# A change to a kernel

A Trainium2 kernel in raw Bass. Each change is traced through the code before it is run; then its result is given, and at the end why.

## The inputs

From the reference program:

~~~python
D_MODEL = 1024
BATCH = 1
SEQ = 512
DEPTH = 1
N_Q_HEADS = 16
N_KV_HEADS = 4
HEAD_DIM = 64
WINDOW = 128
ATTN_BLOCK = WINDOW
SSD_EXPAND = 2
D_INNER = SSD_EXPAND * D_MODEL
SSD_HEAD_DIM = 64
N_SSD_HEADS = D_INNER // SSD_HEAD_DIM
N_SSD_GROUPS = 4
D_STATE = 128
SSD_CONV = 4
CHUNK = 128
D_FF = 2816
FFN_CONV = 3
EPS = 1e-5
NEG = -1e30
Q_DIM = N_Q_HEADS * HEAD_DIM
KV_DIM = N_KV_HEADS * HEAD_DIM
BC_DIM = N_SSD_GROUPS * D_STATE
XBC_DIM = D_INNER + 2 * BC_DIM
IN_SPLITS = (Q_DIM, KV_DIM, KV_DIM, D_INNER, XBC_DIM, N_SSD_HEADS, D_MODEL, D_MODEL)
IN_DIM = sum(IN_SPLITS)
kernel_name = "hybrid_swa_sink_ssd_convffn"
_drawn_inputs = setup_inputs
def setup_inputs(seed: int = 0) -> dict:
    key = jax.random.key(seed)
    ks = jax.random.split(key, 24)
    f32 = jnp.float32
    nrm = lambda k, shape, scale: jax.random.normal(k, shape, f32) * scale
    dt0 = jnp.exp(jax.random.uniform(ks[9], (DEPTH, N_SSD_HEADS), f32,
                                     jnp.log(0.001), jnp.log(0.1)))
    return {
        "x": nrm(ks[0], (BATCH, SEQ, D_MODEL), 1.0),
        "norm1_w": 1.0 + nrm(ks[1], (DEPTH, D_MODEL), 0.02),
        "w_in": nrm(ks[2], (DEPTH, D_MODEL, IN_DIM), D_MODEL ** -0.5),
        "b_gate": nrm(ks[3], (DEPTH, 2 * D_MODEL), 0.02),
        "attn_sinks": nrm(ks[4], (DEPTH, N_Q_HEADS), 0.5),
        "w_attn_o": nrm(ks[5], (DEPTH, Q_DIM, D_MODEL), Q_DIM ** -0.5),
        "ssd_conv_w": nrm(ks[6], (DEPTH, SSD_CONV, XBC_DIM), SSD_CONV ** -0.5),
        "ssd_conv_b": nrm(ks[7], (DEPTH, XBC_DIM), 0.02),
        "dt_bias": dt0 + jnp.log(-jnp.expm1(-dt0)),
        "a_log": jnp.log(jax.random.uniform(ks[10], (DEPTH, N_SSD_HEADS), f32, 1.0, 16.0)),
        "d_skip": 1.0 + nrm(ks[11], (DEPTH, N_SSD_HEADS), 0.02),
        "ssd_norm_w": 1.0 + nrm(ks[12], (DEPTH, D_INNER), 0.02),
        "w_ssd_o": nrm(ks[13], (DEPTH, D_INNER, D_MODEL), D_INNER ** -0.5),
        "w_out": nrm(ks[14], (DEPTH, D_MODEL, D_MODEL), D_MODEL ** -0.5),
        "norm2_w": 1.0 + nrm(ks[15], (DEPTH, D_MODEL), 0.02),
        "w_up": nrm(ks[16], (DEPTH, D_MODEL, 2 * D_FF), D_MODEL ** -0.5),
        "ffn_conv_w": nrm(ks[17], (DEPTH, FFN_CONV, 2 * D_FF), FFN_CONV ** -0.5),
        "ffn_conv_b": nrm(ks[18], (DEPTH, 2 * D_FF), 0.02),
        "w_down": nrm(ks[19], (DEPTH, D_FF, D_MODEL), D_FF ** -0.5),
        "final_norm_w": 1.0 + nrm(ks[20], (D_MODEL,), 0.02),
    }
def setup_inputs(seed=0):
    import zlib
    import numpy as np
    out = dict(_drawn_inputs(seed))
    spreads = {}
    factors = {'norm1_w': 3.161,
     'b_gate': 8.0,
     'attn_sinks': 28.496,
     'ssd_conv_b': 3.838,
     'd_skip': 62.704,
     'ssd_norm_w': 5.556,
     'norm2_w': 4.27,
     'ffn_conv_b': 4.311,
     'final_norm_w': 8.709}
    for name, (base, spread) in spreads.items():
        noise = np.random.default_rng([zlib.crc32(name.encode()), seed]).standard_normal(out[name].shape)
        drawn = base * np.exp(spread * noise) if base else spread * noise
        out[name] = __import__('jax').numpy.asarray(drawn.astype(out[name].dtype))
    for name, factor in factors.items():
        out[name] = (out[name] * factor).astype(out[name].dtype)
    return out
~~~

## The kernel

This version passes the check below. Parts that the changes do not touch are left out, as marked.

~~~python
import concourse.bass as bass
from concourse import mybir
from contextlib import ExitStack
F32 = mybir.dt.float32
F32R = mybir.dt.float32r
I32 = mybir.dt.int32
ALU = mybir.AluOpType
ACT = mybir.ActivationFunctionType
AX = mybir.AxisListType
P = 128
SEQ, D = 512, 1024
NT = SEQ // P
KT = D // P
HQ, HKV, HD = 16, 4, 64
GQ = HQ // HKV
DI = 2 * D
NH, NG, NS = 32, 4, 128
HG = NH // NG
TG = DI // NG // P
XBC = DI + 2 * NG * NS
FF = 2816
FT = FF // P
EPS = 1e-5
NEG = -1e30
# ... lines 25 to 33 left out
CH = 2048
VW = HKV * HD + NH
CHUNKS = [("vd", 0), ("vd", 1), ("k", 0)] + [("q", i) for i in range(4)]
# ... lines 37 to 43 left out
SO_BANK = (0, 2, 4, 0)
# ... lines 45 to 47 left out
AT = {ch: n for n, ch in enumerate(CHUNKS)}
UP0 = AT[("up", 0)]
UP_LOOP = (1, FT // 2 - 1)
def is_loop(kind, i):
    return kind == "up" and UP_LOOP[0] <= i // 2 < UP_LOOP[1]
def opens_loop(kind, i):
    return kind == "up" and i == 2 * UP_LOOP[0]
FORM_B = ("vd", "out", "down")
DONE = {}
# ... lines 57 to 60 left out
        DONE[_c, _p] = _n
    DONE[_c] = _n
VD_ORDER = ((0, 0), (0, 1), (0, 2), (1, 0), (1, 1), (1, 2), (0, 3), (1, 3))
for _k, _ct in enumerate(VD_ORDER):
    DONE[_ct] = _k + 1
DONE[0], DONE[1] = DONE[0, 3], DONE[1, 3]
# ... lines 67 to 70 left out
    DONE[_c2, _p], DONE[_c3, _p] = DONE[_c2 - 1] + 2 * _p + 1, DONE[_c2 - 1] + 2 * _p + 2
DONE[_c2] = DONE[_c2, 3]
N_ATT = NT * HKV
N_SSD = NG * NT
SLOTS = {"PE": 2, "ACT": 3, "DVE": 3, "POOL": 1}
ATT_STAGES = (
# ... lines 77 to 80 left out
SSD_STAGES = (
# ... lines 82 to 86 left out
RIDES = {}
def ride(engine, slot, what, n):
    RIDES.setdefault((engine, slot), []).append((n, what))
def first_unit(n):
    if n < N_SSD // 2:
        return 2 * AT[("ga", 0)] + 2.125 * n
    return 2 * AT[("xs", 6)] - 1 + 1.875 * (n - N_SSD // 2)
ATT_AT = (-4.5, -3.25, -2, -0.5, 1, 2.75, 4.5, 6.25, 8, 9.75, 11.5, 12.75, 14, 15.25, 16.5, 18)
# ... lines 95 to 118 left out
def rides_at(engine, c, u, slot=0):
    return sorted(RIDES.get((engine, SLOTS[engine] * (2 * c + u) + slot), []),
                  key=lambda r: r[0] if isinstance(r[0], int) else r[0][0] * NT + NT - 1.5)
def att_step(n):
    return 2 * (n // 8) + n % 2, (n % 8) // 2
def hybrid_layer(nc, x, norm1_w, w_in, b_gate, attn_sinks, w_attn_o, ssd_conv_w, ssd_conv_b, dt_bias,
# ... lines 125 to 127 left out
    with ctx:
        base = 16512
        def sb(name, shape, kb, dt=F32):
            return nc.alloc_sbuf_tensor_at(name, shape, dt, offset=base + int(kb * 1024))
# ... lines 132 to 134 left out
        whi = sb("w_hi", [P, 2, CH], 48, F32R)
        wlo = sb("w_lo", [P, 2, CH], 64, F32R)
# ... lines 137 to 148 left out
        xnat = sb("x_nat", [P, NT, D], 112)
        xsc = sb("x_scaled", [P, 2, D], 128)
        junk = sb("junk", [P, D], 136)
# ... lines 152 to 161 left out
        S = sb("scores", [P, 2, GQ, P], 128)
# ... lines 163 to 186 left out
        fnw = sb("final_norm_row", [P, D], 16)
        fo = sb("final_out", [P, NT, D], 80)
        fjunk = sb("f_junk", [P, 512], 28)
# ... lines 190 to 196 left out
        small = sb("small", [P, 512], 197)
# ... lines 198 to 207 left out
        PS = ctx.enter_context(nc.psum_tensor("banks", [P, 8, 512], F32))
        NX = XBC // P
        PARAM_SIZES = (5 * NX, 4 * FT + 32, 4 * FT)
        CW = lambda k, t: cwh[:, k * NX + t:k * NX + t + 1]
        CB = lambda t: cwh[:, 4 * NX + t:4 * NX + t + 1]
        bg0 = 4 * FT
        snw = pcol[:, 1, bg0 + 16:bg0 + 32]
        def FW(k, j, f):
            if j:
                return fwh[:, k, bass.ds(f, 1)]
            return pcol[:, 1 + k // 2, bass.ds((k % 2) * 2 * FT + f, 1)]
        ss, sd, rs = small[:, 0:8], small[:, 8:16], small[:, 16:24]
        mx, m_, nm, rsum, es, den, rden = [small[:, 104 + 8 * k:112 + 8 * k].rearrange("p (b j) -> p b j", b=2)
                                           for k in range(7)]
        snk = small[:, 52:68]
        epsc = small[:, 68:69]
        ddt = small[:, 320:320 + NT * NH].rearrange("p (t h) -> p t h", t=NT)
        fss, fsd, frs = small[:, 80:84], small[:, 84:88], small[:, 88:92]
        gsd, grs = small[:, 172:176], small[:, 176:180]
        fhs, fhb = small[:, 160:164], small[:, 164:168]
        acs = small[:, 192:192 + NT * NH]
        hss, hsd, hrs = small[:, 92:96], small[:, 96:100], small[:, 100:104]
        acs_d = nc.dram_tensor("acs_scratch", [NH, SEQ], F32, kind="Internal").ap()
        mixa_d = nc.dram_tensor("mixa_scratch", [KT, P, SEQ], F32, kind="Internal").ap()
        gs_d = nc.dram_tensor("gs_scratch", [KT, P, SEQ], F32, kind="Internal").ap()
        PARAM_ROWS = [
            (stage[0:96, 0, :], ssd_conv_w[0].rearrange("k (t p) -> (k t) p", p=P)),
            (stage[96:120, 0, :], ssd_conv_b[0].rearrange("(t p) -> t p", p=P)),
# ... lines 236 to 242 left out
            (dskb[:, :], d_skip[0].unsqueeze(0).broadcast_to([P, NH])),
            (snk, attn_sinks[0].unsqueeze(0).broadcast_to([P, HQ])),
        ]
        def sem(name):
            return ctx.enter_context(nc.semaphore(name))
        n1_in, n2_in, n1_spread = sem("norm1_in"), sem("norm2_in"), sem("norm1_spread")
        n1_copy, n1_pad = sem("norm1_copied"), sem("norm1_padded")
        x_in = [sem(f"x_in{t}") for t in range(NT)]
        params_in = sem("params_in")
        w_in_slot = [sem(f"w_loaded{i}") for i in range(2)]
        w_rounded, w_split = sem("w_rounded"), sem("w_split")
        consts = sem("consts")
        pcols_t, pcols = sem("param_transposed"), sem("params_ready")
        gemm_done = sem("gemm_done")
        n_sq, n_sd, n_rs, n_sc, n_tp, n_hi, n_lo = [sem("n_" + s) for s in (
            "squared", "root", "rstd", "scaled", "transposed", "hi", "lo")]
# ... lines 259 to 282 left out
        so_g, so_a, so_hi, so_lo = [sem("so_" + s) for s in ("gated", "added", "hi", "lo")]
        h_in = sem("h_x_in")
        h_add = sem("h_added")
        u_acc, u_tap, u_tanh, u_silu, u_mul, u_hi, u_lo = [sem("up_" + s) for s in (
            "bias", "tap", "tanh", "silu", "mul", "hi", "lo")]
        dn_add = sem("down_added")
        f_sq, f_sd, f_rs, f_pre, f_left, f_right, fnw_in = [sem("final_" + s) for s in (
            "squared", "root", "rstd", "left_weighted", "left_out", "right_out", "row_in")]
        f_st, f_bias = sem("final_stored"), sem("final_first_half")
        win = w_in[0]
        def down_tiles(i):
            sizes = (3, 3, 4, 4, 4, 4)
            kc = i % 6
            return sum(sizes[:kc]), sizes[kc]
        def chunk_dmas(c):
            kind, i = CHUNKS[c]
            slot = raw[:, c % 2, :]
            def cols(w, k0, nk, c0, nc_):
                return w[k0 * P:(k0 + nk) * P, c0:c0 + nc_].rearrange("(t p) n -> p t n", p=P)
            a = slot.rearrange("p (t n) -> p t n", t=KT)
# ... lines 303 to 339 left out
        def tiles_in(c):
            kind, i = CHUNKS[c]
            if kind == "vd":
                return 4, VW
            if kind == "down":
                return down_tiles(i)[1], 512
            return (4, 512) if kind == "out" else (KT, 256)
        def halves(c):
            n, w = tiles_in(c)
            return (0, (n // 2) * w), ((n // 2) * w, n * w)
# ... lines 350 to 355 left out
        def first_pair(it):
            return isinstance(it, int) and it == 0
        def tile_of(buf, f):
            return buf[:, f, :] if isinstance(f, int) else buf[:, bass.ds(f, 1), :].rearrange("p one l -> p (one l)")
        block = ctx.enter_context(nc.Block())
        @block.sync
        def _(eng):
            def load_up(it, j):
                c = UP0 + j
                slot = raw[:, c % 2, :].rearrange("p (t n) -> p t n", t=KT)
                eng.wait_ge(w_split, 4 * it + 2 * (c - 1))
                src = w_up[0][:, bass.ds(256 * it + j * FF, 256)].rearrange("(t p) n -> p t n", p=P)
                eng.dma_start(slot, src).then_inc(w_in_slot[c % 2], 16)
            for c in range(len(CHUNKS)):
                if opens_loop(*CHUNKS[c]):
                    with eng.Fori(*UP_LOOP) as it:
                        for j in range(2):
                            load_up(it, j)
                if is_loop(*CHUNKS[c]):
                    continue
                for t in ((0,), (1, 2, 3))[c] if c < 2 else ():
                    eng.dma_start(xnat[:, t, :], x[0, t * P:(t + 1) * P, :]).then_inc(x_in[t], 16)
                if c >= 2:
                    eng.wait_ge(w_split, 2 * (c - 1))
                for dst, src in chunk_dmas(c):
                    eng.dma_start(dst, src).then_inc(w_in_slot[c % 2], 16)
                if c == 1:
                    for dst, src in PARAM_ROWS:
                        eng.dma_start(dst, src).then_inc(params_in, 16)
                if c == AT[("so", (2, 1))]:
                    eng.wait_ge(gemm_done, DONE[AT[("gs", 3)]])
                    eng.dma_start(h[:, :, :], x[0].rearrange("(t p) n -> p t n", p=P)).then_inc(h_in, 16)
                if c == AT[("out", 3)]:
                    eng.wait_ge(gemm_done, DONE[AT[("so", (3, 1))]])
                    eng.dma_start(n2row[:, :], norm2_w[0].unsqueeze(0).broadcast_to([P, D])).then_inc(n2_in, 16)
                if c == AT[("down", 3)]:
                    eng.wait_ge(gemm_done, DONE[AT[("up", 21)]])
                    eng.dma_start(fnw[:, :], final_norm_w.unsqueeze(0).broadcast_to([P, D])).then_inc(fnw_in, 16)
            for t in range(NT):
                for nh in range(2) if t == NT - 1 else (slice(0, 2),):
                    if t < NT - 1 or nh == 0:
                        eng.wait_ge(f_left, t + 1)
                    if t < NT - 1 or nh == 1:
                        eng.wait_ge(f_right, t + 1)
                    cols = slice(0, D) if t < NT - 1 else slice(nh * 512, nh * 512 + 512)
                    eng.dma_start(out[0, t * P:(t + 1) * P, cols], fo[:, t, cols]).then_inc(f_st, 16)
            eng.wait_ge(f_st, 16 * (NT + 1))
        @block.gpsimd
        def _(eng):
            n = [0]
            def made(ins):
                n[0] += 1
                ins.then_inc(consts, 1)
# ... lines 409 to 473 left out
        def _(eng):
            A = nc.scalar
            def split(c, pairs=0):
                eng.wait_ge(w_in_slot[c % 2], 16 * pairs + loads_before[c])
                if c >= 4:
                    eng.wait_ge(gemm_done, 4 * pairs + DONE[c - 2])
                for lo_, hi_ in halves(c):
                    A.activation(whi[:, c % 2, lo_:hi_], raw[:, c % 2, lo_:hi_], ACT.Copy).then_inc(w_rounded, 1)
            def norm_square(t, k, src, scratch, total, root):
                if k:
                    eng.wait_ge(n_sq, k)
                A.activation(scratch, src[:, t, :], ACT.Square, accum_out=total[:, t:t + 1]).then_inc(n_sq, 1)
                eng.wait_ge(n_sq, k + 1)
                A.activation(root[:, t:t + 1], total[:, t:t + 1], ACT.Sqrt, bias=epsc, scale=1.0 / D).then_inc(n_sd, 1)
            def norm_round(t, k, hi):
                for hf in range(2):
                    eng.wait_ge(n_tp, 2 * k + hf + 1)
                    A.activation(hi[:, hf * KT // 2:(hf + 1) * KT // 2, t * P:(t + 1) * P],
                                 PS[:, 4 + 2 * (t % 2) + hf, :].rearrange("p (k l) -> p k l", l=P),
                                 ACT.Copy).then_inc(n_hi, 1)
            def rides(c, u, slot):
                for n, what in rides_at("ACT", c, u, slot):
# ... lines 496 to 575 left out
                    elif what == "squares":
                        g, cc = n // NT, n % NT
                        eng.wait_ge(d_y, n + 1)
                        A.activation(yo[:, :].rearrange("p (i l) -> p i l", i=TG),
                                     sz[:, TG * g:TG * g + TG, cc * P:(cc + 1) * P], ACT.Square).then_inc(d_sq, 1)
                    elif what == "group_norm":
                        gg, part = n
                        f = TG * gg + part - 1
                        if part == 0:
                            eng.wait_ge(d_sum, gg + 1)
                            if gg:
                                eng.wait_ge(g_w, TG * gg)
                            A.activation(gsd, PS[:, 7, 0:NT], ACT.Sqrt, bias=epsc, scale=1.0 / (TG * P)).then_inc(g_sd, 1)
                        elif part <= TG:
                            eng.wait_ge(g_w, f + 1)
                            A.activation(y_hi[:, f, :], sz[:, f, :], ACT.Copy).then_inc(g_hi, 1)
            def up_unit(it, j, u):
                b = 2 * j + u
                dst = (cacc, ga2)[j][:, u, :]
                eng.wait_ge(gemm_done, 4 * it + DONE[UP0 + j, u])
                if not first_pair(it):
                    eng.wait_ge(u_lo if j else u_mul, 2 * it + (u - 1))
                A.activation(dst, PS[:, b, :], ACT.Identity, bias=FW(3, j, 2 * it + u),
                             scale=FW(2, j, 2 * it + u)).then_inc(u_acc, 1)
                if j:
                    eng.wait_ge(u_tap, 8 * it + 2 * (2 * j + u) + 2)
                    A.activation(cth[:, u, :], ga2[:, u, :], ACT.Tanh).then_inc(u_tanh, 1)
                    eng.wait_ge(u_mul, 2 * it + u + 1)
                    A.activation(tile_of(act_hi, 2 * it + u), ga2[:, u, :], ACT.Copy).then_inc(u_hi, 1)
            eng.dma_start(n1row[N1P:N1P + 1, :], norm1_w[0].unsqueeze(0)).then_inc(n1_in, 16)
            eng.wait_ge(consts, 1)
            A.activation(small[:, 168:169], epsc, ACT.Sqrt).then_inc(n_tab, 1)
            def square_x(t):
                eng.wait_ge(x_in[t], 16)
                norm_square(t, t, xnat, junk[:, :], ss, sd)
            def round_x(t, hf):
                eng.wait_ge(n_tp, 2 * t + hf + 1)
                A.activation(xn_hi[:, hf * KT // 2:(hf + 1) * KT // 2, t * P:(t + 1) * P],
                             PS[:, 4 + 2 * (t % 2) + hf, :].rearrange("p (k l) -> p k l", l=P),
                             ACT.Copy).then_inc(n_hi, 1)
            def round_w(c, hf):
                if hf == 0:
                    eng.wait_ge(w_in_slot[c], loads_before[c])
                lo_, hi_ = halves(c)[hf]
                A.activation(vhi[:, c, lo_:hi_], raw[:, c, lo_:hi_], ACT.Copy).then_inc(w_rounded, 1)
            square_x(0)
            round_w(0, 0)
            round_w(0, 1)
            eng.wait_ge(n_sc, 1)
            A.activation(n1all[:, :], PS[:, 2, :], ACT.Copy).then_inc(n1_copy, 1)
            round_x(0, 0)
            square_x(1)
# ... lines 628 to 639 left out
            for c, (kind, i) in enumerate(CHUNKS):
# ... lines 641 to 650 left out
                for u in range(2):
                    rides(c, u, 0)
                    if kind in ("k", "q"):
                        eng.wait_ge(gemm_done, DONE[c, u])
                        if kind == "k":
                            A.activation(kT[:, u, :], PS[:, u, :], ACT.Copy).then_inc(qk_ready, 1)
                        else:
                            A.activation(qT[:, 2 * i + u, :], PS[:, u, :], ACT.Copy,
                                         scale=HD ** -0.5).then_inc(qk_ready, 1)
                    elif kind in ("bc", "xs"):
                        t = 2 * i + u + (16 if kind == "bc" else 0)
                        eng.wait_ge(gemm_done, DONE[c, u])
                        if k_conv == 0:
                            eng.wait_ge(pcols, 11)
# ... lines 665 to 681 left out
                    elif kind == "ga":
# ... lines 683 to 686 left out
                        A.activation(cth[:, u, :], PS[:, u, :], ACT.Tanh, scale=0.5,
                                     bias=bgh[:, 2 * i + u:2 * i + u + 1]).then_inc(g_tanh, 1)
                    elif kind == "gs":
                        eng.wait_ge(gemm_done, DONE[c, u])
                        eng.wait_ge(z_out, k_z)
                        if i:
                            eng.wait_ge(gs_sp[u], 16 * i)
                        A.activation(cth[:, u, :], PS[:, u, :], ACT.Tanh, scale=0.5,
                                     bias=bgh[:, 8 + 2 * i + u:8 + 2 * i + u + 1]).then_inc(gs_tanh, 1)
                    elif kind == "so" and i[1] == 1:
                        f = 2 * i[0] + u
                        eng.wait_ge(so_a, f + 1)
                        A.activation(mix_hi[:, f, :], cacc[:, u, :], ACT.Copy, scale=0.5).then_inc(so_hi, 1)
                    elif kind == "up":
                        up_unit(i // 2, i % 2, u)
                    if kind not in ("bc", "xs"):
                        rides(c, u, 1)
                    if kind == "vd" and i == 1 and u == 1:
                        eng.wait_ge(params_in, 16 * len(PARAM_ROWS))
                        A.activation(nA[:, :], nA[:, :], ACT.Exp).then_inc(spa, 1)
                        eng.wait_ge(spc, 1)
                        A.activation(sp[0][:, :], sp[0][:, :], ACT.Exp, scale=-1.0).then_inc(spa, 1)
                    rides(c, u, 2)
                if kind == "out" and i == 3:
# ... lines 711 to 720 left out
                if kind == "down" and i == 8:
                    for t in range(NT):
                        eng.wait_ge(dn_add, t + 1)
                        if t:
                            eng.wait_ge(f_sq, t)
                        A.activation(fjunk[:, :], h[:, t, 0:512], ACT.Square, accum_out=fhs[:, t:t + 1]).then_inc(f_sq, 1)
            for t in range(NT):
                eng.wait_ge(dn_add, NT + t + 1)
                if t == 0:
                    eng.wait_ge(f_bias, 1)
                eng.wait_ge(f_sq, NT + t)
                A.activation(fjunk[:, :], h[:, t, 512:D], ACT.Square, accum_out=fss[:, t:t + 1]).then_inc(f_sq, 1)
                eng.wait_ge(f_sq, NT + t + 1)
                A.activation(fsd[:, t:t + 1], fss[:, t:t + 1], ACT.Sqrt, bias=fhb[:, t:t + 1], scale=1.0 / D).then_inc(f_sd, 1)
                eng.wait_ge(f_rs, t + 1)
                eng.wait_ge(f_pre, t + 1)
                A.activation(fo[:, t, 0:512], fo[:, t, 0:512], ACT.Identity, scale=frs[:, t:t + 1]).then_inc(f_left, 1)
        @block.vector
        def _(eng):
            V = nc.vector
            def bcast(cols, n, width):
                return cols.unsqueeze(2).broadcast_to([P, n, width])
            def split(c, pairs=0):
                for k, (lo_, hi_) in enumerate(halves(c)):
                    eng.wait_ge(w_rounded, 4 * pairs + (2 * c + k + 1))
                    V.tensor_tensor(wlo[:, c % 2, lo_:hi_], raw[:, c % 2, lo_:hi_], f32(whi[:, c % 2, lo_:hi_]),
                                    ALU.subtract).then_inc(w_split, 1)
            def norm_scale(t, k, src, root, inv, dst, row):
                eng.wait_ge(n_sd, k + 1)
                V.reciprocal(inv[:, t:t + 1], root[:, t:t + 1]).then_inc(n_rs, 1)
                eng.wait_ge(n_rs, k + 1)
                if t == 0:
                    eng.wait_ge(n2_in, 16)
                eng.wait_ge(n_tp, 2 * (k - 1))
                V.scalar_tensor_tensor(out=dst[:, t % 2, :], in0=src[:, t, :], scalar=inv[:, t:t + 1], in1=row[:, :],
                                       op0=ALU.mult, op1=ALU.mult).then_inc(n_sc, 1)
            def norm_lo(t, k, hi, lo):
                for hf in range(2):
                    eng.wait_ge(n_hi, 2 * k + hf + 1)
                    part = (slice(0, P), slice(hf * KT // 2, (hf + 1) * KT // 2), slice(t * P, (t + 1) * P))
                    V.tensor_tensor(lo[part], PS[:, 4 + 2 * (t % 2) + hf, :].rearrange("p (k l) -> p k l", l=P),
                                    f32(hi[part]), ALU.subtract).then_inc(n_lo, 1)
            def final_right(t):
                eng.wait_ge(f_rs, t + 1)
                V.scalar_tensor_tensor(out=fo[:, t, 512:D], in0=h[:, t, 512:D], scalar=frs[:, t:t + 1],
                                       in1=fnw[:, 512:D], op0=ALU.mult, op1=ALU.mult).then_inc(f_right, 1)
            n_yo = n_yx = n_stm = 0
            def rides(c, u, slot):
                nonlocal n_yo, n_yx, n_stm
                for n, what in rides_at("DVE", c, u, slot):
                    if what == "group_norm":
                        gg, part = n
                        f = TG * gg + part - 1
                        if part == 0:
                            eng.wait_ge(g_sd, gg + 1)
                            if gg:
                                eng.wait_ge(g_bc, gg)
                            V.reciprocal(grs, gsd).then_inc(g_rs, 1)
                        else:
                            if part <= TG:
# ... lines 781 to 791 left out
                    if what == "cumulated_decay":
                        eng.wait_ge(acs_tp, 1)
                        V.tensor_scalar(nacs[:, :, :].rearrange("p t h -> p (t h)"), PS[:, 3, 0:NT * NH],
                                        -1.0, None, ALU.mult).then_inc(acs_nat, 1)
                        V.tensor_copy(acs, PS[:, 3, 0:NT * NH]).then_inc(acs_nat, 1)
                        V.tensor_copy(cdec[:, :, :].rearrange("p t h -> p (t h)"),
                                      PS[:, 3, NT * NH:2 * NT * NH]).then_inc(acs_nat, 1)
                        eng.wait_ge(acs_nat, 3)
                        V.tensor_tensor(ddt, cdec[:, :, :], nacs[:, :, :], ALU.add).then_inc(d_dd, 1)
                    elif what == "end_decays":
                        eng.wait_ge(d_de, 1)
# ... lines 803 to 929 left out
            def rest_of_x(t, hf):
                eng.wait_ge(n_hi, N1_AT[t, hf])
                part = (slice(0, P), slice(hf * KT // 2, (hf + 1) * KT // 2), slice(t * P, (t + 1) * P))
                V.tensor_tensor(xn_lo[part], PS[:, 4 + 2 * (t % 2) + hf, :].rearrange("p (k l) -> p k l", l=P),
                                f32(xn_hi[part]), ALU.subtract).then_inc(n_lo, 1)
            def rest_of_w(c, hf):
                lo_, hi_ = halves(c)[hf]
                eng.wait_ge(w_rounded, 2 * c + hf + 1)
                V.tensor_tensor(vlo[:, c, lo_:hi_], raw[:, c, lo_:hi_], f32(vhi[:, c, lo_:hi_]),
                                ALU.subtract).then_inc(w_split, 1)
# ... lines 940 to 963 left out
            for c, (kind, i) in enumerate(CHUNKS):
# ... lines 965 to 984 left out
                if kind == "vd" and i == 1:
# ... lines 986 to 988 left out
                    eng.wait_ge(pcols, 3)
                    V.tensor_scalar(cwh[:, 0:5 * NX], pcol[:, 0, 0:5 * NX], 0.5, None, ALU.mult).then_inc(pcols, 1)
                    V.tensor_scalar(bgh[:, :], pcol[:, 1, bg0:bg0 + 16], 0.5, None, ALU.mult).then_inc(pcols, 1)
                    for k in range(4):
                        o = (k % 2) * 2 * FT + FT
                        V.tensor_scalar(fwh[:, k, :], pcol[:, 1 + k // 2, o:o + FT], 0.5, None, ALU.mult).then_inc(pcols, 1)
                    for hh in range(2):
                        V.tensor_copy(dsk[hh * HD:(hh + 1) * HD, :], dskb[hh * HD:(hh + 1) * HD, hh:NH:2]).then_inc(pcols, 1)
                    X = dtr[:, :, :].rearrange("p t h -> p (t h)")
                    e, z, w, pl, r, q_ = (s_[:, :] for s_ in sp)
                    eng.wait_ge(v_ready, 2 * NT)
                    V.tensor_scalar(q_, X, -1.0, None, ALU.mult).then_inc(spd, 1)
                    eng.wait_ge(spd, 1)
                    V.tensor_tensor(e, X, q_, ALU.max).then_inc(spc, 1)
                if kind == "k":
                    eng.wait_ge(spa, 2)
                    def chained(ins):
                        nonlocal n_sp
                        n_sp += 1
                        ins.then_inc(spd, 1)
                        eng.wait_ge(spd, n_sp + 1)
# ... lines 1010 to 1023 left out
                if kind == "down" and i == 9:
                    eng.wait_ge(f_sq, NT)
                    V.tensor_scalar(fhb, fhs, 1.0 / D, EPS, ALU.mult, ALU.add).then_inc(f_bias, 1)
                    eng.wait_ge(fnw_in, 16)
                    for t in range(NT):
                        V.tensor_tensor(fo[:, t, 0:512], h[:, t, 0:512], fnw[:, 0:512], ALU.mult).then_inc(f_pre, 1)
                if kind in FORM_B and kind != "vd":
                    add, nh, last = (h_add, i // 2, i % 2 == 1) if kind == "out" else (dn_add, i // 6, i % 6 == 5)
                    if last:
                        for t in range(NT):
                            eng.wait_ge(gemm_done, DONE[c, t])
                            if kind == "out" and nh == 0 and t == 0:
                                eng.wait_ge(h_in, 16)
                            hv = h[:, t, nh * 512:nh * 512 + 512]
                            V.tensor_tensor(hv, hv, PS[:, (4, 0)[nh] + t, :], ALU.add).then_inc(add, 1)
                            if kind == "out" and nh == 1:
                                if t == NT - 1:
                                    norm_scale(t, NT + t, h, hsd, hrs, hsc, n2row)
                                    split(c + 2)
                                if t:
                                    norm_lo(t - 1, NT + t - 1, hn_hi, hn_lo)
# ... lines 1045 to 1048 left out
                            if kind == "down" and nh == 1:
                                if t:
                                    final_right(t - 1)
                                eng.wait_ge(f_sd, t + 1)
                                V.reciprocal(frs[:, t:t + 1], fsd[:, t:t + 1]).then_inc(f_rs, 1)
                        if kind == "out" and nh == 1:
                            norm_lo(NT - 1, 2 * NT - 1, hn_hi, hn_lo)
                    continue
                for u in range(2):
# ... lines 1058 to 1061 left out
                    if kind in ("bc", "xs"):
# ... lines 1063 to 1065 left out
                        for back in (1, 2, 3):
                            if back > 1:
                                eng.wait_ge(c_tap, 3 * k_conv + back - 1)
                            V.scalar_tensor_tensor(out=acc[:, back:SEQ], in0=b[:, 0:SEQ - back], scalar=CW(3 - back, t),
                                                   in1=acc[:, back:SEQ], op0=ALU.mult, op1=ALU.add).then_inc(c_tap, 1)
                        rides(c, u, 1)
                        eng.wait_ge(c_tanh, k_conv + 1)
                        dst = bc[:, t - 16, :] if kind == "bc" else xs[:, t, :]
                        V.scalar_tensor_tensor(out=dst, in0=cth[:, u, :], scalar=1.0, in1=acc,
                                               op0=ALU.add, op1=ALU.mult).then_inc(c_out, 1)
                        k_conv += 1
                    elif kind == "z":
# ... lines 1078 to 1080 left out
                        V.scalar_tensor_tensor(out=sz[:, 2 * i + u, :], in0=cth[:, u, :], scalar=1.0, in1=b,
                                               op0=ALU.add, op1=ALU.mult).then_inc(z_out, 1)
                        k_z += 1
                    elif kind == "ao":
                        eng.wait_ge(gemm_done, DONE[c, u])
                        eng.wait_ge(g_tanh, 2 * i + u + 1)
                        if i:
# ... lines 1088 to 1106 left out
        def _(eng):
            T = nc.tensor
            freed_by = {}
            def take(b, sem_, value):
                if b in freed_by:
                    eng.wait_ge(*freed_by[b])
                freed_by[b] = (sem_, value)
            def three(out_, w, m, first, last):
                T.matmul(out_, w[0], m[0], start=first, stop=False)
                T.matmul(out_, w[0], m[1], start=False, stop=False)
                return T.matmul(out_, w[1], m[0], start=False, stop=last)
            def norm_transposes(t, k, src):
                b = 4 + 2 * (t % 2)
                eng.wait_ge(n_sc, NT + k + 1)
                for hf in range(2):
                    take(b + hf, n_lo, 2 * k + hf + 1)
                    for j in range(4):
                        kt = 4 * hf + j
                        ins = T.transpose(PS[:, b + hf, j * P:(j + 1) * P], src[:, t % 2, kt * P:(kt + 1) * P], ident[:, :])
                    ins.then_inc(n_tp, 1)
# ... lines 1127 to 1248 left out
            def up_unit(it, j, u):
                c = UP0 + j
                eng.wait_ge(u_tap, 8 * it + 2 * (2 * j + u) - 6)
                for kt in range(KT):
                    if u == 0 and kt in (0, KT // 2):
                        eng.wait_ge(w_split, 4 * it + 2 * c + 1 + (kt > 0))
                    w_ = slice(kt * 256 + u * P, kt * 256 + (u + 1) * P)
                    ins = three(PS[:, 2 * j + u, :], (whi[:, c % 2, w_], wlo[:, c % 2, w_]),
                                (hn_hi[:, kt, :], hn_lo[:, kt, :]), kt == 0, kt == KT - 1)
                ins.then_inc(gemm_done, 1)
            def warm(n):
                for _ in range(n):
                    T.matmul(PS[:, 0, 0:P], ones[:, :], ones[:, :], start=True, stop=True)
            def turn_x(t, hf):
                b = 4 + 2 * (t % 2) + hf
                eng.wait_ge(n_sc, 2 * t + hf + 1)
                take(b, n_lo, N1_AT[t, hf])
                for j in range(4):
                    kt = 4 * hf + j
                    ins = T.transpose(PS[:, b, j * P:(j + 1) * P], xsc[:, t % 2, kt * P:(kt + 1) * P], ident[:, :])
                ins.then_inc(n_tp, 1)
            def vd_block(c, t):
                if c == 0:
                    take(t, v_ready, 2 * (t + 1))
                eng.wait_ge(n_lo, N1_AT[t, c])
                tok = slice(t * P, (t + 1) * P)
                for kt in range(4):
                    if t == 0 and kt in (0, 2):
                        eng.wait_ge(w_split, 2 * c + 1 + (kt > 0))
                    cols_ = slice(kt * VW, (kt + 1) * VW)
                    ins = three(PS[:, t, 0:VW], (xn_hi[:, 4 * c + kt, tok], xn_lo[:, 4 * c + kt, tok]),
                                (vhi[:, c, cols_], vlo[:, c, cols_]), c == 0 and kt == 0, c == 1 and kt == 3)
                ins.then_inc(gemm_done, 1)
# ... lines 1282 to 1310 left out
            for c, (kind, i) in enumerate(CHUNKS):
# ... lines 1312 to 1329 left out
                if kind in FORM_B:
# ... lines 1331 to 1336 left out
                    else:
# ... lines 1338 to 1340 left out
                        took = dn_add
                        eng.wait_ge(u_lo, k0 + nk)
                    nth = {"out": i // 2, "down": i // 6}[kind]
                    cs = (c - 1, c) if (kind, i) == ("out", 3) else (c,)
                    for t in range(NT):
                        if first:
                            take(b0 + t, took, NT * nth + t + 1)
                        for ck in cs:
                            kb = k0 - 4 * (c - ck)
                            tok = slice(t * P, (t + 1) * P)
                            for kt in range(nk):
                                if t == 0 and kt in (0, half):
                                    eng.wait_ge(w_split, 2 * ck + 1 + (kt > 0))
                                cols_ = slice(kt * width, (kt + 1) * width)
                                ins = three(PS[:, b0 + t, 0:width], (mh[:, kb + kt, tok], ml[:, kb + kt, tok]),
                                            (whi[:, ck % 2, cols_], wlo[:, ck % 2, cols_]),
                                            first and ck == cs[0] and kt == 0, last and ck == c and kt == nk - 1)
                            ins.then_inc(gemm_done, 1)
                        if len(cs) == 2 and t:
                            norm_transposes(t - 1, NT + t - 1, hsc)
                    continue
                for u in range(2):
                    b, k0, first, last = u, 0, True, True
# ... lines 1364 to 1411 left out
_INS = ["x", "norm1_w", "w_in", "b_gate", "attn_sinks", "w_attn_o", "ssd_conv_w", "ssd_conv_b", "dt_bias",
        "a_log", "d_skip", "ssd_norm_w", "w_ssd_o", "w_out", "norm2_w", "w_up", "ffn_conv_w", "ffn_conv_b",
        "w_down", "final_norm_w"]
def kernel(**inputs):
# ... lines 1416 to 1421 left out
    for name in _INS:
        a = _np.ascontiguousarray(inputs[name])
        arrays[f"in_{name}"] = a
        args.append(nc.dram_tensor(f"in_{name}", a.shape, _mybir.dt.from_np(a.dtype), kind="ExternalInput").ap())
    out = nc.dram_tensor("out_0", (1, SEQ, D), F32, kind="ExternalOutput").ap()
# ... lines 1427 to 1430 left out
~~~

## The check

Each version is built for the chip and then run in the instruction-level simulator with its race detector on. The run must end, and the outputs must be finite and agree with the reference within bounds. A version can fail by a data race, a semaphore race, a deadlock, NaN or inf, wrong values, a read of memory that it has not written, or a refusal by the build. The simulator fills memory that was never written with NaN and refuses most reads of bytes that still belong to an earlier tile. The race detector takes semaphore waits and drains, with what follows from them, as order. Queue order serves between TensorE's matmuls and transposes, except in the row-tile case below; on another engine it does not order a compute instruction's write after an earlier compute instruction's read, whatever the distance. It also counts as data races, when nothing orders them, two engines on one PSUM bank and 32-partition quadrant, reads included; two matmuls from different row tiles of one tiling mode into one bank and quadrant; and two Pool instructions in which different Q7 cores both read or both write the same 16 partitions, the cores being counted from each operand's start partition. A wait on an engine's compute instruction covers its earlier compute instructions. Most reads of SBUF or PSUM bytes last written under another tensor's name are refused, padding included.

## Change 1, to the kernel above

~~~diff
--- before.py
+++ after.py
@@ -223,9 +223,10 @@
         epsc = small[:, 68:69]
         ddt = small[:, 320:320 + NT * NH].rearrange("p (t h) -> p t h", t=NT)
         fss, fsd, frs = small[:, 80:84], small[:, 84:88], small[:, 88:92]
-        gsd, grs = small[:, 172:176], small[:, 176:180]
+        gsd, grs = small[:, 174:178], small[:, 178:182]
         fhs, fhb = small[:, 160:164], small[:, 164:168]
         acs = small[:, 192:192 + NT * NH]
+        fpart = small[:, 171:173]
         hss, hsd, hrs = small[:, 92:96], small[:, 96:100], small[:, 100:104]
         acs_d = nc.dram_tensor("acs_scratch", [NH, SEQ], F32, kind="Internal").ap()
         mixa_d = nc.dram_tensor("mixa_scratch", [KT, P, SEQ], F32, kind="Internal").ap()
@@ -246,6 +247,7 @@
         def sem(name):
             return ctx.enter_context(nc.semaphore(name))
         n1_in, n2_in, n1_spread = sem("norm1_in"), sem("norm2_in"), sem("norm1_spread")
+        x_left_in, n_left = sem("x_left_in0"), sem("n_left_squared")
         n1_copy, n1_pad = sem("norm1_copied"), sem("norm1_padded")
         x_in = [sem(f"x_in{t}") for t in range(NT)]
         params_in = sem("params_in")
@@ -286,8 +288,8 @@
         u_acc, u_tap, u_tanh, u_silu, u_mul, u_hi, u_lo = [sem("up_" + s) for s in (
             "bias", "tap", "tanh", "silu", "mul", "hi", "lo")]
         dn_add = sem("down_added")
-        f_sq, f_sd, f_rs, f_pre, f_left, f_right, fnw_in = [sem("final_" + s) for s in (
-            "squared", "root", "rstd", "left_weighted", "left_out", "right_out", "row_in")]
+        f_sq, f_sd, f_rs, f_pre, f_left, f_right, f_part, f_early, fnw_in = [sem("final_" + s) for s in (
+            "squared", "root", "rstd", "left_weighted", "left_out", "right_out", "part_biased", "summed_but_last", "row_in")]
         f_st, f_bias = sem("final_stored"), sem("final_first_half")
         win = w_in[0]
         def down_tiles(i):
@@ -374,6 +376,10 @@
                 if is_loop(*CHUNKS[c]):
                     continue
                 for t in ((0,), (1, 2, 3))[c] if c < 2 else ():
+                    if t == 0:
+                        eng.dma_start(xnat[:, 0, 0:512], x[0, 0:P, 0:512]).then_inc(x_left_in, 16)
+                        eng.dma_start(xnat[:, 0, 512:D], x[0, 0:P, 512:D]).then_inc(x_in[0], 16)
+                        continue
                     eng.dma_start(xnat[:, t, :], x[0, t * P:(t + 1) * P, :]).then_inc(x_in[t], 16)
                 if c >= 2:
                     eng.wait_ge(w_split, 2 * (c - 1))
@@ -392,13 +398,11 @@
                     eng.wait_ge(gemm_done, DONE[AT[("up", 21)]])
                     eng.dma_start(fnw[:, :], final_norm_w.unsqueeze(0).broadcast_to([P, D])).then_inc(fnw_in, 16)
             for t in range(NT):
-                for nh in range(2) if t == NT - 1 else (slice(0, 2),):
-                    if t < NT - 1 or nh == 0:
-                        eng.wait_ge(f_left, t + 1)
-                    if t < NT - 1 or nh == 1:
-                        eng.wait_ge(f_right, t + 1)
-                    cols = slice(0, D) if t < NT - 1 else slice(nh * 512, nh * 512 + 512)
-                    eng.dma_start(out[0, t * P:(t + 1) * P, cols], fo[:, t, cols]).then_inc(f_st, 16)
+                if t < NT - 1:
+                    eng.wait_ge(f_left, t + 1)
+                eng.wait_ge(f_right, t + 1)
+                cols = slice(0, D) if t < NT - 1 else slice(256, D)
+                eng.dma_start(out[0, t * P:(t + 1) * P, cols], fo[:, t, cols]).then_inc(f_st, 16)
             eng.wait_ge(f_st, 16 * (NT + 1))
         @block.gpsimd
         def _(eng):
@@ -605,6 +609,17 @@
             eng.dma_start(n1row[N1P:N1P + 1, :], norm1_w[0].unsqueeze(0)).then_inc(n1_in, 16)
             eng.wait_ge(consts, 1)
             A.activation(small[:, 168:169], epsc, ACT.Sqrt).then_inc(n_tab, 1)
+            def square_x0():
+                left, bias = small[:, 169:170], small[:, 170:171]
+                eng.wait_ge(x_left_in, 16)
+                A.activation(junk[:, 0:512], xnat[:, 0, 0:512], ACT.Square, accum_out=left).then_inc(n_left, 1)
+                eng.wait_ge(n_left, 1)
+                A.activation(bias, left, ACT.Identity, bias=epsc, scale=1.0 / D).then_inc(n_left, 1)
+                eng.wait_ge(x_in[0], 16)
+                A.activation(junk[:, 512:D], xnat[:, 0, 512:D], ACT.Square, accum_out=ss[:, 0:1]).then_inc(n_sq, 1)
+                eng.wait_ge(n_left, 2)
+                eng.wait_ge(n_sq, 1)
+                A.activation(sd[:, 0:1], ss[:, 0:1], ACT.Sqrt, bias=bias, scale=1.0 / D).then_inc(n_sd, 1)
             def square_x(t):
                 eng.wait_ge(x_in[t], 16)
                 norm_square(t, t, xnat, junk[:, :], ss, sd)
@@ -618,7 +633,7 @@
                     eng.wait_ge(w_in_slot[c], loads_before[c])
                 lo_, hi_ = halves(c)[hf]
                 A.activation(vhi[:, c, lo_:hi_], raw[:, c, lo_:hi_], ACT.Copy).then_inc(w_rounded, 1)
-            square_x(0)
+            square_x0()
             round_w(0, 0)
             round_w(0, 1)
             eng.wait_ge(n_sc, 1)
@@ -729,6 +744,19 @@
                 if t == 0:
                     eng.wait_ge(f_bias, 1)
                 eng.wait_ge(f_sq, NT + t)
+                if t == NT - 1:
+                    A.activation(fjunk[:, 0:256], h[:, t, 512:768], ACT.Square, accum_out=fss[:, t:t + 1]).then_inc(f_sq, 1)
+                    eng.wait_ge(dn_add, NT + t + 2)
+                    A.activation(fjunk[:, 256:512], h[:, t, 768:D], ACT.Square, accum_out=fpart[:, 0:1]).then_inc(f_sq, 1)
+                    eng.wait_ge(f_sq, NT + t + 2)
+                    eng.wait_ge(f_part, 1)
+                    A.activation(fsd[:, t:t + 1], fpart[:, 0:1], ACT.Sqrt, bias=fpart[:, 1:2], scale=1.0 / D).then_inc(f_sd, 1)
+                    eng.wait_ge(f_rs, t + 1)
+                    eng.wait_ge(f_pre, NT)
+                    A.activation(fo[:, t, 0:256], fo[:, t, 0:256], ACT.Identity, scale=frs[:, t:t + 1]).then_inc(f_left, 1)
+                    eng.wait_ge(f_left, NT)
+                    eng.dma_start(out[0, t * P:(t + 1) * P, 0:256], fo[:, t, 0:256]).then_inc(f_st, 16)
+                    break
                 A.activation(fjunk[:, :], h[:, t, 512:D], ACT.Square, accum_out=fss[:, t:t + 1]).then_inc(f_sq, 1)
                 eng.wait_ge(f_sq, NT + t + 1)
                 A.activation(fsd[:, t:t + 1], fss[:, t:t + 1], ACT.Sqrt, bias=fhb[:, t:t + 1], scale=1.0 / D).then_inc(f_sd, 1)
@@ -762,8 +790,23 @@
                                     f32(hi[part]), ALU.subtract).then_inc(n_lo, 1)
             def final_right(t):
                 eng.wait_ge(f_rs, t + 1)
+                if t == NT - 1:
+                    eng.wait_ge(f_pre, NT + 2)
+                    V.tensor_scalar(fo[:, t, 256:D], fo[:, t, 256:D], frs[:, t:t + 1], None, ALU.mult).then_inc(f_right, 1)
+                    return
                 V.scalar_tensor_tensor(out=fo[:, t, 512:D], in0=h[:, t, 512:D], scalar=frs[:, t:t + 1],
                                        in1=fnw[:, 512:D], op0=ALU.mult, op1=ALU.mult).then_inc(f_right, 1)
+            def last_quarter(k, t=NT - 1):
+                cols = slice(512 + 256 * k, 768 + 256 * k)
+                if k == 0:
+                    eng.wait_ge(f_early, 1)
+                V.tensor_tensor(h[:, t, cols], h[:, t, cols], PS[:, 4, 256 * k:256 * k + 256], ALU.add).then_inc(dn_add, 1)
+                eng.wait_ge(dn_add, NT + t + 1 + k)
+                V.tensor_tensor(fo[:, t, cols], h[:, t, cols], fnw[:, cols], ALU.mult).then_inc(f_pre, 1)
+                if k == 0:
+                    eng.wait_ge(f_sq, NT + t + 1)
+                    V.scalar_tensor_tensor(out=fpart[:, 1:2], in0=fss[:, t:t + 1], scalar=1.0 / D, in1=fhb[:, t:t + 1],
+                                           op0=ALU.mult, op1=ALU.add).then_inc(f_part, 1)
             n_yo = n_yx = n_stm = 0
             def rides(c, u, slot):
                 nonlocal n_yo, n_yx, n_stm
@@ -1027,6 +1070,9 @@
                     eng.wait_ge(fnw_in, 16)
                     for t in range(NT):
                         V.tensor_tensor(fo[:, t, 0:512], h[:, t, 0:512], fnw[:, 0:512], ALU.mult).then_inc(f_pre, 1)
+                if kind == "down" and i == 10:
+                    eng.wait_ge(gemm_done, DONE[c, NT - 1])
+                    V.tensor_tensor(h[:, NT - 1, 512:D], h[:, NT - 1, 512:D], PS[:, NT - 1, :], ALU.add).then_inc(f_early, 1)
                 if kind in FORM_B and kind != "vd":
                     add, nh, last = (h_add, i // 2, i % 2 == 1) if kind == "out" else (dn_add, i // 6, i % 6 == 5)
                     if last:
@@ -1035,6 +1081,14 @@
                             if kind == "out" and nh == 0 and t == 0:
                                 eng.wait_ge(h_in, 16)
                             hv = h[:, t, nh * 512:nh * 512 + 512]
+                            if kind == "down" and nh == 1 and t == NT - 1:
+                                last_quarter(0)
+                                final_right(t - 1)
+                                eng.wait_ge(gemm_done, DONE[c, t] + 1)
+                                last_quarter(1)
+                                eng.wait_ge(f_sd, t + 1)
+                                V.reciprocal(frs[:, t:t + 1], fsd[:, t:t + 1]).then_inc(f_rs, 1)
+                                break
                             V.tensor_tensor(hv, hv, PS[:, (4, 0)[nh] + t, :], ALU.add).then_inc(add, 1)
                             if kind == "out" and nh == 1:
                                 if t == NT - 1:
@@ -1348,13 +1402,23 @@
                         for ck in cs:
                             kb = k0 - 4 * (c - ck)
                             tok = slice(t * P, (t + 1) * P)
+                            ends = last and not (kind == "down" and t == NT - 1) or kind == "down" and (i, t) in ((5, NT - 1), (10, NT - 1))
+                            if kind == "down" and i == 11 and t == NT - 1:
+                                take(4, dn_add, NT)
+                                for n0 in (0, 256):
+                                    for kt in range(nk):
+                                        cols_ = slice(kt * width + n0, kt * width + n0 + 256)
+                                        ins = three(PS[:, 4, n0:n0 + 256], (mh[:, kb + kt, tok], ml[:, kb + kt, tok]),
+                                                    (whi[:, c % 2, cols_], wlo[:, c % 2, cols_]), kt == 0, kt == nk - 1)
+                                    ins.then_inc(gemm_done, 1)
+                                continue
                             for kt in range(nk):
                                 if t == 0 and kt in (0, half):
                                     eng.wait_ge(w_split, 2 * ck + 1 + (kt > 0))
                                 cols_ = slice(kt * width, (kt + 1) * width)
                                 ins = three(PS[:, b0 + t, 0:width], (mh[:, kb + kt, tok], ml[:, kb + kt, tok]),
                                             (whi[:, ck % 2, cols_], wlo[:, ck % 2, cols_]),
-                                            first and ck == cs[0] and kt == 0, last and ck == c and kt == nk - 1)
+                                            first and ck == cs[0] and kt == 0, ends and ck == c and kt == nk - 1)
                             ins.then_inc(gemm_done, 1)
                         if len(cs) == 2 and t:
                             norm_transposes(t - 1, NT + t - 1, hsc)
~~~

### Trace

1. Hunks in order.
- `gsd, grs` move to `small` columns 174:178 and 178:182; new `fpart` at 171:173.
- New semaphores `x_left_in`, `n_left`, `f_part`, `f_early`.
- Sync: x tile 0 is loaded as two halves, on `x_left_in` and `x_in[0]`.
- Sync: the final stores become four DMAs; tile 3 stores columns 256:1024 after `f_right` only.
- ScalarE: `square_x0` replaces `square_x(0)`, using `small` 169:170 and 170:171, `junk`, `ss`, `sd`.
- ScalarE: the final tile 3 squares two quarters, takes a root from `fpart`, scales and stores `fo[:, 3, 0:256]`.
- VectorE: `final_right(3)` scales `fo[:, 3, 256:D]`; `last_quarter` reads `PS[:, 4, ...]`.
- VectorE: at down 10, `PS[:, 3, :]` is added into `h[:, 3, 512:D]` (`f_early`).
- VectorE: at down 11, t = 3 runs `last_quarter(0)`, `final_right(2)`, `last_quarter(1)`.
- TensorE: `ends` moves the stop flag; down 11, t = 3 writes bank 4 in two 256-column groups, one `gemm_done` each.

2. Do the new columns of `small` overlap? `mx` to `rden` cover 104:160, `fhs`/`fhb` 160:168, the table warm-up 168, `left` 169, `bias` 170, `fpart` 171:173, `gsd` 174:178, `grs` 178:182, `acs` starts at 192. All printed ranges are disjoint, and all lie in the one tensor `small`.

3. Is tile 0 of x complete before it is read? The first Square waits `x_left_in >= 16`; the second waits `x_in[0] >= 16`. The bias op waits `n_left >= 1` for `left`. The Sqrt waits `n_left >= 2` and `n_sq >= 1`, and computes sqrt(right/D + left/D + eps), the same quantity as before. `n_sq` gains one and `n_sd` one, as in `norm_square`. For t = 1, `eng.wait_ge(n_sq, k)` with k = 1 names the right-half Square and so covers the earlier left-half Square before `junk` is rewritten. The VectorE reader of `xnat` (`scale_x`) is left out; a wait on `n_sd` would inherit both loads.

4. Store counts. Sync issues four stores and ScalarE one: 5 × 16 = 80 = `16 * (NT + 1)`. Only the full count is awaited. Columns 0:256 and 256:1024 of tile 3 are disjoint and complete. The ScalarE store follows `eng.wait_ge(f_left, NT)`, met by its own fourth increment. `f_right` reaches 4 only if `final_right(3)` is called after the loop; the `break` skips no call of it, since the old body called only `final_right(t - 1)`. That call lies in left-out lines.

5. Which banks do the down groups use? The old reader is `PS[:, (4, 0)[nh] + t, :]`: banks 4 to 7 for down 0 to 5, banks 0 to 3 for down 6 to 11. Tile 3's right half therefore accumulates in bank 3. `ends` is true at (5, 3) and (10, 3), and at `last` for other tiles. At (10, 3) bank 3 holds K tiles 0 to 17; VectorE adds it after `gemm_done >= DONE[c, NT - 1]`. TensorE writes banks 0 to 2 and 4 afterwards, never bank 3. Chunk 11 adds K tiles 18 to 21 through bank 4, so the sum is whole.

6. Is bank 4 free when TensorE first writes it? `take(4, dn_add, NT)` waits on the earlier `freed_by[4]`, set at down 0 by `take(b0 + t, took, NT * nth + t + 1)` to (`dn_add`, 1). That increment is the add which read bank 4 at down 5, t = 0. The first write is ordered.

7. Are the two groups in bank 4 kept apart from VectorE's read? Let G = `DONE[c, 3]` for down 11. TensorE runs n0 = 0: twelve matmuls into `PS[:, 4, 0:256]`, the last raising `gemm_done` to G. It then runs n0 = 256: twelve matmuls into `PS[:, 4, 256:512]`, raising it to G + 1. No `wait_ge` and no `take` stands between or inside the two trips of `for n0 in (0, 256)`. VectorE passes `eng.wait_ge(gemm_done, DONE[c, t])` at G, waits `f_early >= 1` (its own earlier add), and issues `V.tensor_tensor(h[:, t, cols], h[:, t, cols], PS[:, 4, 256 * k:256 * k + 256], ALU.add)` with k = 0. The wait for G + 1 comes only later, before `last_quarter(1)`. The read of columns 0:256 is ordered after the first group but neither before nor after the second. Both accesses cover 128 partitions of bank 4, so all four quadrants. The Trainium skill's "PSUM — Partial Sum Buffer" states that a TensorE write and a VectorE read of one bank and quadrant collide even at disjoint columns, and that the guard must go by bank and quadrant, not by address. The check counts this pair as a data race.

8. Could G be counted differently? Part of the `DONE` table is left out, but the diff does not alter it, and the old code gave one increment per tile. If G named the second increment, G + 1 would never be reached among the printed lines. The old count makes G the first increment, so step 7 stands.

9. Do the written bits harm the values? The second group's `start=True` clears the bits of bank 4, not the data. The first group is finished in queue order and receives no further matmul, so its sums survive.

10. Remaining counts at t = 3. `dn_add` is 7 after t = 2; `last_quarter(0)` makes 8 and waits 8; `last_quarter(1)` makes 9 and waits 9. ScalarE waits 8, then `f_sq >= 7`, squares (8), waits `dn_add >= 9`, squares (9), waits `f_sq >= 9` and `f_part >= 1`. VectorE's `f_part` op waits `f_sq >= 8`, which needs only `dn_add >= 8`. `final_right(2)` needs `f_rs >= 3`, raised at t = 2. `f_sd` reaches 4, then `f_rs` 4. `f_pre` goes 4, 5, 6, and `final_right(3)` waits 6. No cycle appears.

11. Writers before readers. `fpart[:, 0:1]` is written by the second Square and read after `f_sq >= 9`; `fpart[:, 1:2]` after `f_part`. `fhb` is ordered through `f_bias`, awaited by ScalarE before the Square behind `f_sq` 8. The root is sqrt((left + q0 + q1)/D + eps). `fo[:, 3, 256:512]` was written at down 9 and is covered by `f_pre >= 6`. ScalarE scales 0:256 and VectorE 256:1024, disjoint. Each new VectorE add has one PSUM input, and the store is issued from ScalarE out of SBUF, a legal source.

12. Weighing. The arithmetic, the counts and the startup split close on printed waits. One fault remains: VectorE's read of `PS[:, 4, 0:256]` in `last_quarter(0)` and TensorE's matmuls into `PS[:, 4, 256:512]` have no order between them on any schedule. The forecast is a PSUM bank conflict on bank 4 near the end of the kernel, reported as a data race.

Verdict before the run: it fails with a data race (chance of passing: 5 in 100).

### Result

The version failed with a data race.

~~~text
PsumBankConflict: PSUM bank conflict (core 0): DVE READ(banks) and the earlier PE WRITE(banks) both use PSUM bank 4, partitions 0-31, and nothing orders them: the earlier instruction is PE instruction #4727 and engine DVE is only synchronized with PE instructions through #4715.
Prior Instruction I-8462 :  PE Matmult out=[dt.float32@banks_set+2304:[[4096, 128], [1, 256]]] in=[dt.float32r@w_hi_52_set+1792:[[4096, 128], [1, 256]], dt.float32r@act_lo_110_set+11136:[[11264, 128], [1, 128]]] start_tensor_calc=False stop_tensor_calc=True tile_size=(128, 128) tile_position=(0, 0)  update:S[gemm_done]++1
Current Instruction I-3854 : DVE TensorTensor wait:S[final_summed_but_last]>=1 out=[dt.float32@h_103_set+3584:[[4096, 128], [1, 256]]] in=[dt.float32@h_103_set+3584:[[4096, 128], [1, 256]], dt.float32@banks_set+2048:[[4096, 128], [1, 256]]] op=AluOpType.add  update:S[down_added]++1
~~~

## Trying a fix

Step 7 found it: I-3854 is `last_quarter(0)` reading bank 4; I-8462, PE #4727, ends the `n0 = 256` group, twelve matmuls past #4715. A repair can separate the banks: bank 5 keeps the early first-quarter read, whereas waiting for both groups would undo it.

~~~diff
--- before.py
+++ after.py
@@ -801,5 +801,5 @@
                 if k == 0:
                     eng.wait_ge(f_early, 1)
-                V.tensor_tensor(h[:, t, cols], h[:, t, cols], PS[:, 4, 256 * k:256 * k + 256], ALU.add).then_inc(dn_add, 1)
+                V.tensor_tensor(h[:, t, cols], h[:, t, cols], PS[:, 4 + k, 0:256], ALU.add).then_inc(dn_add, 1)
                 eng.wait_ge(dn_add, NT + t + 1 + k)
                 V.tensor_tensor(fo[:, t, cols], h[:, t, cols], fnw[:, cols], ALU.mult).then_inc(f_pre, 1)
@@ -1405,9 +1405,9 @@
                             ends = last and not (kind == "down" and t == NT - 1) or kind == "down" and (i, t) in ((5, NT - 1), (10, NT - 1))
                             if kind == "down" and i == 11 and t == NT - 1:
-                                take(4, dn_add, NT)
                                 for n0 in (0, 256):
+                                    take(4 + n0 // 256, dn_add, NT)
                                     for kt in range(nk):
                                         cols_ = slice(kt * width + n0, kt * width + n0 + 256)
-                                        ins = three(PS[:, 4, n0:n0 + 256], (mh[:, kb + kt, tok], ml[:, kb + kt, tok]),
+                                        ins = three(PS[:, 4 + n0 // 256, 0:256], (mh[:, kb + kt, tok], ml[:, kb + kt, tok]),
                                                     (whi[:, c % 2, cols_], wlo[:, c % 2, cols_]), kt == 0, kt == nk - 1)
                                     ins.then_inc(gemm_done, 1)
~~~

The first quarter is read from bank 4 while TensorE writes bank 5, and bank 5 is read only after the next `gemm_done`. Its earlier user, down 5 at t = 1, is awaited through `take` as `dn_add >= 2`; later printed down groups use banks 0 to 3. No count changes. The remaining risk is a left-out use of bank 5 or a later fault that the stop hid; the printed waits make both unlikely. Chance of passing: 90 in 100.

The patched version passed the check.

The waits of the patched code keep the early read, and with the pieces in banks 4 and 5 the simulator reports no conflict; the patched version was not run on a chip. It cures the fault and gives up nothing of the change but one more bank. The `dn_add >= 2` wait and banks 0 to 3 were inferred from the printed reader, since `b0` is left out; the pass shows that bank 5 was free. No hunk of the change was tested alone.

## Why change 1 failed

The rule is in the Trainium skill's "PSUM — Partial Sum Buffer": two engines on one bank and quadrant collide even at disjoint columns. Before the change, each printed down group filled its bank and was read after that group's last `gemm_done`, so no write was left to meet the read. A chip would be harmed if the two overlap: that page reports status 1004 and mostly wrong data for the reader (not run).

The trace in hindsight. Step 7 decided it. Step 8 rested on the left-out part of `DONE`; synchronization through #4715 confirms that `DONE[c, 3]` is the first increment. Step 5 took the banks from the reader because `b0` is left out, and step 6 assumed no left-out `take` of bank 4. Steps 3 and 4 rested on the left-out `scale_x` and the call of `final_right(3)`. The patched version alters neither and passed, which settles both doubts for the simulator.

To carry over. When a matmul output is split into column pieces so that one piece can be read early, compute the bank and quadrant of each piece and check that the early reader is ordered against every TensorE write into that bank and quadrant. Disjoint columns of one bank and quadrant do not separate two engines.
